# Hybrid attention and convolution transformer block with a gated feed-forward network

A Trainium2 kernel in Tile, and a series of changes to it. Each change is traced through the code, then its result is given.

The float32 operands of the large products are split into an F32R high and low part, and `mm3` accumulates three matmuls per block in a PSUM bank. After attention and convolution, the feed-forward layer runs as `Pair` objects of seven products each, which fill two tiles of `hidden` at a time. The first nine pairs of hidden blocks are turned by `g_steps` into split blocks in `gs_d`, which `fetch_blocks` brings back for the `Group` products that add into `x1`; the other four blocks go through `g_d` and are multiplied in the tail by `gemm_cols`. In the main loop `in_order(True, (T, V, A))` keeps the tensor, vector and scalar engines each in code order, while DMAs and tile slots are ordered by data dependences and by the release of earlier tiles. The tail sums squares per column part into `stf`, takes the reciprocal root and stores `outT`.

## The kernel

This version passes the check below. Parts that the changes do not touch are left out, as marked.

~~~python
import math
from contextlib import ExitStack
from functools import partial
import concourse.bass as bass
import concourse.tile as tile
from concourse import mybir
from concourse.masks import make_identity
from concourse._compat import with_exitstack
F32 = mybir.dt.float32
F32R = mybir.dt.float32r
AF = mybir.ActivationFunctionType
ALU = mybir.AluOpType
AX = mybir.AxisListType
P = 128
S = 1024
D = 1024
KD = D // P
KH = KD // 2
H = 4
DQ = 64
CONV = 31
NCV = 4
DFF = 2816
NFF = DFF // P
EPS = 1e-6
LAM_INIT = 0.8 - 0.6 * math.exp(0.0)
N_BUCKETS = 32
HB = 512
NSLOT = 32
NXS = 7
E2A = 500
NAD = 3
NWV = 2
NXB = 9
WQ = (2, 2)
XA = 2
# ... lines 37 to 41 left out
KS = (5, 6)
QS = (0, 0, 2, 3, 3, 6, 7, 8)
EP = 2
NL = 2
AS = 1
W2 = 6
QL = 1
NCA = 1
NGA = 1
PLAN = [
    "W1 F9 S7,0 S7,1 F5 S6,0 W0 C5 S6,1 N6 N7 F5 S5,0 F4 S5,1 T3,0 T3,1 S4,0 F1 F2 S4,1 T3,2 T3,3 F4 N5 F2 C2 V3 N4 T2,0 S3 F1 T2,1 T2,2 F2 S2 N3 F6 N2 V2 T1,0 F1 Y1,0 T1,1 S1 S0 Y1,1 N0 F4 N1 Y1,2 V1 Y1,3 F5 C4 F1 T0,0 C5 F4 V0 Y0,0 F6 Y0,1 F6 Y0,2 Y0,3 C5 G0 G1",
    "W1 F9 S7,0 S7,1 W0 F5 F2 S6,0 S6,1 F5 N7 S5,0 C1 C1 N6 C3 S5,1 F5 T3,0 T3,1 F2 S4,0 T3,2 S4,1 T3,3 C1 F4 F1 C3 V3 F1 N4 N5 F2 T2,0 S2 T2,1 S3 T2,2 N3 F2 F2 C1 V2 F4 N2 T1,0 S1 T1,1 F1 Y1,0 N1 Y1,1 S0 Y1,2 F4 V1 N0 Y1,3 F5 T0,0 F2 C4 V0 F6 Y0,0 Y0,1 F6 Y0,2 C1 C1 G0 Y0,3 C3 G1",
    "W1 W0 F2 F9 S7,0 S7,1 F5 C1 S6,0 S6,1 N7 F6 N6 C2 S5,0 C2 S5,1 F4 F2 T3,0 T3,1 S4,0 S4,1 F1 T3,2 N5 T3,3 F4 N4 V3 T2,0 C1 F2 S3 T2,1 F2 S2 T2,2 C2 F2 N2 N3 V2 F5 T1,0 S1 T1,1 Y1,0 S0 F1 Y1,1 F1 N1 Y1,2 F3 V1 Y1,3 F5 C1 C4 N0 T0,0 F4 V0 Y0,0 F5 Y0,1 C5 Y0,2 F6 Y0,3 C2 C4 G0 G1 C2",
    "C1 F7 W0 S7,0 S7,1 F6 S6,0 F1 W1 S6,1 N6 F7 N7 S5,0 F3 C4 S5,1 F5 T3,0 T3,1 S4,0 T3,2 S4,1 N5 T3,3 N4 F3 V3 C2 F5 T2,0 T2,1 S3 S2 F1 T2,2 N3 N2 F2 V2 F3 F2 T1,0 S1 Y1,0 T1,1 S0 Y1,1 Y1,2 Y1,3 N0 C2 V1 N1 T0,0 F3 V0 C9 F3 Y0,0 F1 Y0,1 F6 F5 Y0,2 G0 G1 Y0,3",
]
WL = (2, 5, 9)
ORD = "100"
CG = (2, 4)
CO = (1, 2)
OAD = 2
AG = (0, 0, 0, 1, 0, 0, 1, 0, 1, 0, 0, 0, 2, 1, 0, 1)
WS = 2
OCH = False
WA = (0, 0, 0, 0, 4, 4, 5, 5, 7)
AO = (0, 0, 1, 0, 0, 0, 2, 0)
AW = ((1, 0, 0, 1, 0, 7, 3, 0), (0, 0, 0, 0, 0, 0, 0, 0))
NWB = 10
LEAD = 6
LEAD2 = 4
NST = 9
GP = 3
GB = ("A11", "S1", "S2", "S4", "S3", "A12", "A22")
CN = ((4, 0), (5, 0), (5, 1), (6, 0), (7, 0))
A_MAX = 2.0 ** 64 * (1.0 - 2.0 ** -24)
SQ_MAX = 2.0 ** 118 * (1.0 - 2.0 ** -20)
O_BADA = 0
O_N1G = 48
O_N2G = 56
O_FG = 64
O_CB = 72
O_LNG = 76
O_LNB = 80
O_BOC = 84
O_SUBG = 92
O_CW = 93
N_VEC = O_CW + NCV * CONV
@with_exitstack
def tile_hybrid_block(ctx: ExitStack, tc: tile.TileContext, xT, vecs, cvec, lamv, relb, bsel, bmask, jrev,
                      w_ada, w_v, w_in, w_oa, w_oc, w_out, w_fi, w_fo, outT):
    nc = tc.nc
    class Chain:
        def __init__(self):
            self.last = None
        def __call__(self, f, *args, **kw):
            if self.last is None:
                self.last = f(*args, **kw)
            else:
                with tc.issue_after(self.last.ins):
                    self.last = f(*args, **kw)
            return self.last
    class Engine:
        def __init__(self, engine):
            self.engine, self.chain, self.last = engine, None, None
        def __getattr__(self, name):
            return partial(self.run, getattr(self.engine, name))
        def run(self, f, *args, **kw):
            self.last = self.chain(f, *args, **kw) if self.chain else f(*args, **kw)
            return self.last
    V, A, T, G = Engine(nc.vector), Engine(nc.scalar), Engine(nc.tensor), nc.gpsimd
    def in_order(on, engines):
        for e in engines:
            e.chain = Chain() if on else None
    const = ctx.enter_context(tc.tile_pool(name="const", bufs=1))
    wp = ctx.enter_context(tc.tile_pool(name="wp", bufs=2))
    tp = ctx.enter_context(tc.tile_pool(name="tp", bufs=4))
    sp = ctx.enter_context(tc.tile_pool(name="sp", bufs=NSLOT))
    dp = ctx.enter_context(tc.tile_pool(name="dp", bufs=1, space=bass.MemoryType.DRAM))
    def slot(name, dt=F32):
        return sp.tile([P, S], dt, tag="s4", name=name)
    def t2(name, dt=F32):
        return tp.tile([P, HB], dt, tag="t2", name=name)
    def table(name, after):
        with tc.issue_after(after.ins):
            return A.preload_act_table_set(name)
    def ln_exp_table(after):
        return table("natural_log_exp_and_others", after)
    def hf_sl(hf):
        return slice(hf * HB, (hf + 1) * HB)
    def split_hi(dst, src, scale=1.0):
        return A.activation(dst, src, AF.Copy, scale=scale)
    def split(hi, lo, src):
        split_hi(hi, src)
        V.tensor_tensor(out=lo, in0=src, in1=hi.bitcast(F32), op=ALU.subtract)
    def modulate(hi, lo, tmp, x, rstd, scale, shift):
        V.scalar_tensor_tensor(out=tmp, in0=x, scalar=scale, in1=rstd, op0=ALU.mult, op1=ALU.mult)
        A.activation(hi, tmp, AF.Identity, bias=shift)
        V.scalar_tensor_tensor(out=lo, in0=tmp, scalar=shift, in1=hi.bitcast(F32), op0=ALU.add, op1=ALU.subtract)
    class Weights:
        def __init__(self, src, n, name):
            self.src, self.n, self.name = src, n, name
        def load(self):
            self.raw = wp.tile([P, D], F32, tag="wraw", name=f"wr_{self.name}")
            if len(self.src.shape) == 3:
                k = self.src.shape[0]
                nc.sync.dma_start(self.raw[:, :self.n].rearrange("p (a n) -> p a n", a=k),
                                  self.src.rearrange("a p n -> p a n"))
            else:
                nc.sync.dma_start(self.raw[:, :self.n], self.src)
        def high(self):
            self.hi = wp.tile([P, D], F32R, tag="whi", name=f"wh_{self.name}")
            split_hi(self.hi[:, :self.n], self.raw[:, :self.n])
        def low(self):
            self.lo = wp.tile([P, D], F32R, tag="wlo", name=f"wl_{self.name}")
            V.tensor_tensor(out=self.lo[:, :self.n], in0=self.raw[:, :self.n], in1=self.hi.bitcast(F32)[:, :self.n],
                            op=ALU.subtract)
        def all(self):
            self.load()
            self.high()
            self.low()
            return self.hi, self.lo
    def load_w(src, n, name):
        return Weights(src, n, name).all()
    def mm3(out, sh, sl, mh, ml, start, stop, **kw):
        T.matmul(out, sh, mh, start=start, stop=False, **kw)
        T.matmul(out, sh, ml, start=False, stop=False, **kw)
        T.matmul(out, sl, mh, start=False, stop=stop, **kw)
    def gemm_cols(ps, w, acts, cs):
        n = len(acts)
        for k, (ah, al) in enumerate(acts):
            ks = slice(k * P, (k + 1) * P)
            mm3(ps, w[0][:, ks], w[1][:, ks], ah[:, cs], al[:, cs], k == 0, k == n - 1)
    def gemm_half(ps, w, acts, hf):
        gemm_cols(ps, w, acts, hf_sl(hf))
    def sum_squares(st, m, src, n=KD, dve=False, one=False):
        sq = t2("sq")[:, 0:st.shape[-1]]
        if dve:
# ... lines 178 to 188 left out
        return last
    def rstd_from(pss, scale, after=None, new=None):
        if after is not None:
            table("natural_log", after)
        rs = []
        for ps in pss:
            r = (new or t2)("rstd")[:, 0:ps.shape[-1]]
            rs.append(r)
            lns = A.activation(r, ps, AF.Ln, bias=eps, scale=scale)
        with tc.issue_after(lns.ins):
            for r in rs:
                A.activation(r, r, AF.Exp, scale=-0.5)
        return rs
    def col(g, k):
        return cols[:, g * KD + k:g * KD + k + 1]
    def ada_sum(g, k, ch, run=lambda f, *a, **kw: f(*a, **kw)):
        i = g * KD + k
        run(V.tensor_tensor_reduce, out=ch, in0=ch, in1=crow, scale=1.0, scalar=bada[:, i:i + 1], op0=ALU.mult,
            op1=ALU.add, accum_out=col(g, k))
        if g in (1, 4):
            og = (O_N1G if g == 1 else O_N2G) + k
            run(V.tensor_tensor, out=col(g, k), in0=col(g, k), in1=vec[:, og:og + 1], op=ALU.mult)
    ada_todo = [(g, k) for g in (2, 4, 3, 5) for k in range(KD)]
    ada_in = []
    def ada_fetch(pool, tag, bufs=1):
        if len(ada_todo) > KD:
            ch = pool.tile([P, D], F32, tag=tag, name="ada1", bufs=bufs)
            nc.sync.dma_start(ch, w_ada[ada_todo[0]])
            ada_in.append((ada_todo.pop(0), ch, (tag, bufs)))
    def ada_step(pool, n=1, fixed=False):
        for _ in range(n):
            if ada_in:
# ... lines 221 to 228 left out
    def conv_steps(p, n):
# ... lines 230 to 232 left out
        def tap(s):
            return vec[:, cw + CONV - 1 - s:cw + CONV - s]
        for a in range(S - n, -1, -n):
            src = u[p]
            acc = conv_pool[0].tile([P, n], F32, tag=f"cacc{n}", name="cacc", bufs=1)
# ... lines 238 to 260 left out
    GA = 2 * H + 2 * NCV
    vec = const.tile([P, N_VEC], F32, name="vec")
    nc.sync.dma_start(vec, vecs)
    ident = const.tile([P, P], F32, name="ident")
    ones = const.tile([P, P], F32, name="ones")
    G.memset(ones, 1.0)
    make_identity(nc, ident)
    small = const.tile([P, 16], F32, name="small")
# ... lines 269 to 273 left out
    crow = const.tile([P, D], F32, name="crow")
    nc.sync.dma_start(crow[0:1, :], cvec)
    bada = const.tile([P, 6 * KD], F32, name="bada")
# ... lines 277 to 280 left out
    pad = const.tile([P, 16], F32, name="pad")
    G.memset(pad, 0.0)
    cols = const.tile([P, 6 * KD], F32, name="cols")
# ... lines 284 to 290 left out
    psG = ctx.enter_context(tc.tile_pool(name="psG", bufs=2, space=bass.MemoryType.PSUM))
    def bankG(name):
        return psG.tile([P, HB], F32, tag="G", name=name)
    with tc.tile_pool(name="psS", bufs=2, space=bass.MemoryType.PSUM) as psS, \
            tc.tile_pool(name="psT", bufs=2, space=bass.MemoryType.PSUM) as psT:
        def bankT(name):
            return psT.tile([P, HB], F32, tag="T", name=name)
        def rms_stat(get, dve=False):
            ps = bankT("stat")
            for k in range(KD):
                sum_squares(ps, k, get(k), KD, dve and k % 2)
            return rstd_from([ps], 1.0 / D)[0]
        def make_h(k, hf, xf, rstd):
            hs = hf_sl(hf)
            modulate(hhi[k][:, hs], hlo[k][:, hs], xf, xf, rstd, col(1, k), col(0, k))
        def qk_tiles(h):
            return [q_tiles(h)] + k_tiles(h)
        def q_tiles(h):
            return [slot(f"qp{h}{j}", F32R) for j in range(2)]
# ... lines 310 to 315 left out
        def rows(j):
            return slice(j * DQ, (j + 1) * DQ)
# ... lines 318 to 332 left out
        def evac_v(ps, t):
            for h in range(H):
                split_hi(vf[h][:, t * P:(t + 1) * P], ps[:, h * P:(h + 1) * P])
        with tc.tile_pool(name="st", bufs=2) as st:
            def xtile(k, hf):
                t = st.tile([P, HB], F32, tag="xs", name=f"xs{k}", bufs=NXB)
                nc.sync.dma_start(t, xT[k][:, hf_sl(hf)])
                return t
            def ada_load(k):
                adas.append([])
                for g in range(2):
                    ch = st.tile([P, D], F32, tag="ada", name="adac", bufs=NAD)
                    nc.sync.dma_start(ch, w_ada[g, k])
                    adas[k].append(ch)
            def wv_load(k):
                wr = st.tile([P, D], F32, tag="wvr", name="wvr", bufs=NWV)
                nc.sync.dma_start(wr.rearrange("p (a n) -> p a n", a=2), w_v[k:k + 2].rearrange("a p n -> p a n"))
                return wr
            def wv_hi(k):
                wh = slot(f"wvh{k}", F32R)
                act(split_hi, wh, wvr[k // 2])
                wvh.extend([wh[:, 0:HB], wh[:, HB:S]])
                wvs.append(wh)
            def wv_lo(k):
                wl = slot(f"wvl{k}", F32R)
                vec_(V.tensor_tensor, out=wl, in0=wvr[k // 2], in1=wvs[k // 2].bitcast(F32), op=ALU.subtract)
                wvl.extend([wl[:, 0:HB], wl[:, HB:S]])
            def wqk_load():
                for j in range(2):
                    raw = wp.tile([P, D], F32, tag="wraw", name="wqk")
                    nc.sync.dma_start(raw, w_in[j * H])
                    wqr.append(raw)
            def wqk_split(j):
                hi = wp.tile([P, D], F32R, tag="whi", name="wqkh")
                lo = wp.tile([P, D], F32R, tag="wlo", name="wqkl")
# ... lines 368 to 407 left out
            vps = [psS.tile([P, S], F32, tag="S", name="vacc") for _ in range(2)]
            gps = [bankG("g0q"), bankG("g0k")]
            hs = hf_sl(0)
            def xn(k):
                if k < KD:
                    vec_(V.tensor_tensor, out=xs[k], in0=xs[k], in1=r0, op=ALU.mult)
            def lo0(k):
                vec_(V.tensor_tensor, out=hlo[k][:, hs], in0=xs[k], in1=hhi[k].bitcast(F32)[:, hs], op=ALU.subtract)
# ... lines 416 to 466 left out
            vps = [psS.tile([P, S], F32, tag="S", name="vacc") for _ in range(2)]
# ... lines 468 to 480 left out
        wt = ax.enter_context(tc.tile_pool(name="wt", bufs=8))
        Bw = wt.tile([P, H, 2 * P], F32, name="Bw", tag="Bw", bufs=1)
# ... lines 483 to 502 left out
        brow = dp.tile([H, 384], F32, name="brow")
# ... lines 504 to 515 left out
        class Proj:
            def __init__(self, col, begin, evac):
                self.begin, self.evac = begin, evac
                self.w = Weights(w_in[col], D, f"in{col}")
            def step(self, s):
                hf, k = divmod(s, KD)
                if s == 0:
                    self.out = self.begin()
                if k == 0:
                    self.ps = bankG("proj")
                ks = slice(k * P, (k + 1) * P)
                mm3(self.ps, self.w.hi[:, ks], self.w.lo[:, ks], hhi[k][:, hf_sl(hf)], hlo[k][:, hf_sl(hf)],
                    k == 0, k == KD - 1)
                if k == KD - 1:
                    self.evac(self.ps, self.out, hf)
        def copy_half(ps, t, hf):
            A.activation(t[:, hf_sl(hf)], ps, AF.Copy)
        qks = {0: qk}
        gts = {}
        def q_proj(h):
            def begin():
                qks[h] = [q_tiles(h)]
                return qks[h]
            return Proj(h, begin, evac_q)
        def k_proj(h):
            def begin():
                qks[h].extend(k_tiles(h))
                return qks[h]
            return Proj(H + h, begin, evac_k)
        def lin_proj(p):
            def begin():
                u.append(slot(f"u{p}"))
                return u[p]
            return Proj(2 * H + p, begin, copy_half)
        def gate_proj(p):
            def begin():
                gts[p] = wt.tile([P, S], F32, tag="gt", name=f"gt{p}", bufs=1)
                return gts[p]
            return Proj(2 * H + NCV + p, begin, copy_half)
        def ga_proj(m):
            def begin():
                y.append(slot(f"y{m}"))
                return y[m]
            return Proj(GA + m, begin, copy_half)
# ... lines 560 to 579 left out
        class Softmax:
            def __init__(self, h, i, qk):
                self.h, self.i, self.qk, self.n = h, i, qk, (i + 1) * P
                st = tp.tile([P, 16], F32, tag="mn", name="mn", bufs=4)
# ... lines 584 to 601 left out
            def run(self, j):
                mn, w0 = self.mn, self.w0
                if self.n > HB:
                    ps = psS.tile([P, S], F32, tag="S", name="sc")
                    self.scores(j, ps)
                    V.tensor_reduce(out=mn[:, 2 + j:3 + j], in_=ps[:, 0:w0], axis=AX.X, op=ALU.min)
                    e = wt.tile([P, S], F32, tag="e", name="e", bufs=4)
                    self.softmax(j, ps, e)
                    self.es.append(e)
                elif j == 0:
                    pt = psS.tile([P, S], F32, tag="S", name="sc")
                    et = wt.tile([P, S], F32, tag="e", name="e", bufs=4)
# ... lines 614 to 633 left out
        def turn(jp, t, ws):
# ... lines 635 to 645 left out
            th, tl = (wt.tile([P, n], F32R, tag=f"wt{n}", name=nm, bufs=2 if last else 6) for nm in ("wth", "wtl"))
# ... lines 647 to 663 left out
            def __init__(self, h, hf):
                self.af = aT[h][:, hf_sl(hf)]
            def square(self):
                self.sq = t2("asq")
                A.activation(self.sq, self.af, AF.Square, scale=2.0 ** -5)
# ... lines 669 to 675 left out
            def newton(self):
                V.scalar_tensor_tensor(out=self.sq, in0=self.ps, scalar=heps, in1=self.sq, op0=ALU.add, op1=ALU.mult)
                A.activation(self.sq, self.sq, AF.Copy, bias=1.5, scale=-0.5 * self.sc)
            def scale(self):
                V.tensor_tensor(out=self.r, in0=self.r, in1=self.sq, op=ALU.mult)
                V.scalar_tensor_tensor(out=self.r, in0=self.ps, scalar=SQ_MAX, in1=self.r, op0=ALU.is_lt, op1=ALU.mult)
                V.scalar_tensor_tensor(out=self.af, in0=self.af, scalar=g08, in1=self.r, op0=ALU.mult, op1=ALU.mult)
# ... lines 683 to 696 left out
            def F_(n):
                done[0] += n
                n = round(done[0] * nsteps / weight) - done[1]
                done[1] += n
                project(n)
# ... lines 702 to 707 left out
            def S_(i, j=0):
                if j == 0:
                    sm[i] = Softmax(h, i, qk)
                sm[i].run(j)
            def N_(i):
                wf[i] = weights(sm[i].es, sm[i].ls, sm[i].n)
            def T_(jp, *ts):
                for t in ts:
                    tw.setdefault(jp, []).append(turn(jp, t, (wf[2 * jp], wf[2 * jp + 1])))
            def V_(jp):
                av_pair(h, jp, tw[jp], vh, vl)
            def W_(hf):
                split(vh[:, hf_sl(hf)], vl[:, hf_sl(hf)], vf[h][:, hf_sl(hf)])
            def Y_(hf, stage):
                if stage == 0:
                    nm[hf] = Norm(h, hf)
                (nm[hf].square, nm[hf].rsqrt, nm[hf].newton, nm[hf].scale)[stage]()
# ... lines 725 to 745 left out
    with tc.tile_pool(name="ps2", bufs=6, space=bass.MemoryType.PSUM) as ps2, ExitStack() as fxs:
        sxs = ExitStack()
        sx = sxs.enter_context(tc.tile_pool(name="sx", bufs=NXS))
        def xslot(name, dt=F32):
            return sx.tile([P, S], dt, tag="x4", name=name)
        def bank(name):
            return ps2.tile([P, HB], F32, tag="B", name=name)
        conv_pool[0] = sx
        convs.extend(conv_steps(p, S) for p in range(NCA, NCV))
        class ConvNorm:
            def means(self):
                advance(convs, S)
                self.mus = []
                acc = sx.tile([P, S], F32, tag=f"cacc{S}", name="csum", bufs=1)
# ... lines 760 to 781 left out
            def scales(self):
                pvs = [bankG("var") for _ in range(2)]
                for hf in range(2):
                    T.matmul(pvs[hf], ones, self.sqs[hf], start=True, stop=True)
                self.rs = rstd_from(pvs, 1.0 / (NCV * P), self.last)
# ... lines 787 to 799 left out
        def squares():
            cn.squares()
            ada_fetch(sx, f"cacc{S}")
        stages = dict(zip(CN, (cn.means, cn.center, squares, cn.scales, cn.finish)))
        def ga(m, w, low):
            y.append(xslot(f"y{m}"))
            for hf in range(2):
# ... lines 807 to 810 left out
                if hf == 0:
                    low()
                    if m == NGA:
                        split_a(range(AS, H))
        def oa(m0, w, low):
            for i, m in enumerate((m0, m0 + 1)):
                for hf in range(2):
# ... lines 818 to 821 left out
                    if i == 0 and hf == 1:
                        low()
        def gc(m, w, low):
            sgcs.append(slot(f"sgc{m}"))
            for hf in range(2):
# ... lines 827 to 850 left out
        def split_a(hs):
            for h in hs:
                aacts.append((slot(f"ah{h}", F32R), slot(f"al{h}", F32R)))
                split(*aacts[h], aT[h])
# ... lines 855 to 867 left out
        h2acts = []
        def oc(m0, w, low):
            for i, m in enumerate((m0, m0 + 1)):
                yh = slot(f"yh{m}", F32R)
# ... lines 872 to 886 left out
            def __init__(self, hf):
                self.hs = hf_sl(hf)
                self.one = hf == 0
# ... lines 890 to 904 left out
            def scale(self, m):
                x = x1[m][:, self.hs]
                V.scalar_tensor_tensor(out=x, in0=x, scalar=col(4, m), in1=self.r, op0=ALU.mult, op1=ALU.mult)
            def shift(self, m):
                x = x1[m][:, self.hs]
                A.activation(x, x, AF.Identity, bias=col(3, m))
            def apply(self, m):
                self.scale(m)
                self.shift(m)
        norms = [Norm2(hf) for hf in range(2)]
        x1_d = dp.tile([KD, P, S], F32, name="x1_d")
        g_d = dp.tile([NFF, P, S], F32, name="g_d")
        gs_d = dp.tile([NST * 7, P, S], F32R, name="gs_d")
        acts = {}
        fx, ada_last = [], []
        def fslot(name, dt=F32):
            return fx[0].tile([P, S], dt, tag="raw", name=name, bufs=2)
        def act_block(name, j, src):
            t = slot(f"{name}_{j}", F32R)
            acts.setdefault(name, []).append(t)
            split(t[:, :HB], t[:, HB:], src)
        def apply0(m):
            norms[0].apply(m)
            act_block("A11" if m < KH else "A12", m % KH, x1[m][:, :HB])
        def wo(i, w, low):
            hf, m = divmod(i, KD)
            hs = hf_sl(hf)
            if i == 0:
                ada_step(None, len(ada_in), OCH)
                sxs.close()
                fx.append(fxs.enter_context(tc.tile_pool(name="fx", bufs=1)))
# ... lines 936 to 958 left out
        class Pair:
            PRODUCTS = (("A11", "B11", "X"), ("S1", "T1", "Z"), ("S2", "T2", "X"), ("S4", "B22", "Z"),
# ... lines 961 to 967 left out
            def shape(self, ap):
                return ap
            def raw(self, odd):
                if odd:
                    return fx[0].tile([P, D], F32, tag="raw", name="rawu", bufs=2)
                return wp.tile([P, D], F32, tag="wraw", name="rawg")
            def load(self):
                raw = []
                for n in range(2):
                    raw.append(self.raw(self.up))
                    nc.sync.dma_start(raw[n], w_fi[self.f + n + (NFF if self.up else 0)])
                (b11, b21), (b12, b22) = ((t[:, :HB], t[:, HB:]) for t in raw)
                self.b = dict(B11=b11, B21=b21, B12=b12, B22=b22)
            def source(self, name):
                b, n = self.b, self.n
                if name == "T1":
                    self.t = fx[0].tile([P, S], F32, tag="tt", name="tt", bufs=2)
# ... lines 985 to 988 left out
                return b[name]
            def prepare(self, p):
                self.low(self.high(p))
            def high(self, p):
                name = self.PRODUCTS[p][1]
                src = self.b[name] if name in self.b else self.source(name)
                w = self.w[name] = weight_block()
                split_hi(self.shape(w[:, :self.n]), src)
                return w, src
            def low(self, part):
                w, src = part
                n = self.n
                V.tensor_tensor(out=self.shape(w[:, n:2 * n]), in0=src, in1=self.shape(w[:, :n].bitcast(F32)),
                                op=ALU.subtract)
            def blocks(self, name):
                return acts[name]
            def product(self, p, part=None):
                an, bn, x = self.PRODUCTS[p]
                part = part or range(self.n // P)
                if part[0] == 0:
                    self.first = x not in self.banks
                first = self.first
                if first and part[0] == 0:
                    self.banks[x] = bank("f" + x.lower())
                w = self.w[bn]
                for k in part:
                    a = self.blocks(an)[k]
                    ks = slice(k * P, (k + 1) * P)
                    ls = slice(self.n + k * P, self.n + (k + 1) * P)
                    mm3(self.banks[x], w[:, ks], w[:, ls], a[:, :HB], a[:, HB:], first and k == 0,
                        k == self.n // P - 1, skip_group_check=not first)
            def keep(self, name, x):
                self.kept[name] = t2("kept" + name)
                A.activation(self.kept[name], self.banks[x], AF.Copy)
            def out(self, hf, n, x, kept=None):
                sg = hidden[self.f + n] = hidden.get(self.f + n) or slot(f"g{self.f + n}")
                sg, ps = sg[:, hf_sl(hf)], self.banks[x]
                if not self.up:
                    if kept:
                        V.tensor_tensor(out=sg, in0=ps, in1=self.kept[kept], op=ALU.add)
# ... lines 1029 to 1035 left out
            def evacuate(self, p):
                if p == 0:
                    self.keep("a", "X")
                elif p == 1:
                    self.keep("c", "Z")
                elif p == 2:
                    self.keep("b", "X")
                elif p == 3:
                    self.out(0, 1, "Z", "b")
                elif p == 4:
                    self.out(1, 1, "X", "c")
                    self.store(1)
                elif p == 5:
                    self.out(0, 0, "Y", "a")
                else:
                    self.out(1, 0, "X")
                    self.store(0)
            def store(self, n):
                f = self.f + n
                if self.up and f >= 2 * NST:
                    G.dma_start(g_d[f], hidden[f])
        class Group(Pair):
            n = GP * P
            OUT = ((0, 0, "X"), (1, 1, "Z"), (0, 1, "X"), (0, 1, "Z"), (1, 1, "X"), (0, 0, "Y"), (1, 0, "X"))
            def __init__(self, i):
                super().__init__(i)
                self.g, self.m = i // (KD // 2), i % (KD // 2) * 2
            def shape(self, ap):
                return ap.rearrange("p (a n) -> p a n", n=P)
            def load(self):
                b = []
                for n in range(2):
                    raw = self.raw(self.up)
                    c0 = self.g * 2 * self.n
                    nc.sync.dma_start(raw[:, :2 * self.n], w_fo[self.m + n][:, c0:c0 + 2 * self.n])
                    t = raw[:, :2 * self.n].rearrange("p (a h n) -> p h a n", h=2, n=P)
                    b.append((t[:, 0], t[:, 1]))
                (b11, b21), (b12, b22) = b
                self.b = dict(B11=b11, B21=b21, B12=b12, B22=b22)
            def blocks(self, name):
                return gacts[self.g][name]
            def evacuate(self, p):
                hf, n, x = self.OUT[p]
                t = x1[self.m + n][:, hf_sl(hf)]
                V.scalar_tensor_tensor(out=t, in0=self.banks[x], scalar=col(5, self.m + n), in1=t, op0=ALU.mult,
                                       op1=ALU.add)
        def g_steps(i):
            a11, a21 = (hidden[2 * i][:, hf_sl(hf)] for hf in range(2))
            a12, a22 = (hidden[2 * i + 1][:, hf_sl(hf)] for hf in range(2))
            def put(name, src):
                t = slot("gst", F32R)
                split(t[:, :HB], t[:, HB:], src)
                G.dma_start(gs_d[i * 7 + GB.index(name)], t)
            def summed(name, out, x, y, op=ALU.subtract):
                def f():
                    t = out if out is not None else t2("gs1")
                    V.tensor_tensor(out=t, in0=x, in1=y, op=op)
                    put(name, t)
                return f
            return [lambda: put("A12", a12), lambda: put("A22", a22), lambda: put("A11", a11),
                    summed("S1", None, a21, a22, ALU.add), summed("S3", a21, a11, a21), summed("S2", a11, a22, a21),
                    summed("S4", a12, a12, a11)]
        hidden = {}
        pairs = [Pair(i) for i in range(NFF)]
        order = [(pairs[j], p) for p in (0, 5, 1, 2, 3, 4, 6) for j in range(2)]
        order += [(g, p) for g in pairs[2:] for p in range(7)]
        nblock, nfx = [0], [NWB - 4]
        def weight_block():
            n = nblock[0] % (nfx[0] + 4)
            nblock[0] += 1
            if n < nfx[0]:
                return fx[0].tile([P, D], F32R, tag="wb", name="wb", bufs=NWB - 4)
            return wp.tile([P, D], F32R, tag="whi" if n % 2 else "wlo", name="wbp")
        def prepare(n):
            if n < len(order):
                order[n][0].prepare(order[n][1])
        def both(*ns):
            parts = [(order[n][0], order[n][0].high(order[n][1])) for n in ns]
            for g, part in parts:
                g.low(part)
        def staged(*stages):
            for i in range(KH + len(stages) - 1):
                for k, f in enumerate(stages):
                    if 0 <= i - k < KH:
                        f(i - k)
        def new_block(name):
            acts[name] = [None] * KH
        sums1 = {}
        def scale1(j):
            for m in (j, KH + j):
                norms[1].scale(m)
            acts["S1"][j] = slot(f"S1_{j}", F32R)
            t = sums1[j] = two[j % 2].t[:, HB:]
            V.tensor_tensor(out=t, in0=x1[j][:, HB:], in1=x1[KH + j][:, HB:], op=ALU.add)
            A.activation(acts["S1"][j][:, :HB], t, AF.Identity, bias=bsum[:, j:j + 1])
            for m in (j, KH + j):
                norms[1].shift(m)
        def low1(j):
            t = acts["S1"][j]
            V.scalar_tensor_tensor(out=t[:, HB:], in0=sums1[j], scalar=bsum[:, j:j + 1],
                                   in1=t[:, :HB].bitcast(F32), op0=ALU.add, op1=ALU.subtract)
        def high(name, j, src):
            t = acts[name][j] = slot(f"{name}_{j}", F32R)
            split_hi(t[:, :HB], src)
        def low(name, j, src):
            t = acts[name][j]
            V.tensor_tensor(out=t[:, HB:], in0=src, in1=t[:, :HB].bitcast(F32), op=ALU.subtract)
        def sums(j):
            a11, a21, a22 = x1[j][:, :HB], x1[j][:, HB:], x1[KH + j][:, HB:]
            V.tensor_tensor(out=a21, in0=a11, in1=a21, op=ALU.subtract)
            V.tensor_tensor(out=a11, in0=a22, in1=a21, op=ALU.subtract)
            high("S2", j, a11)
        def sum4(j):
            a12 = x1[KH + j][:, :HB]
            V.tensor_tensor(out=a12, in0=a12, in1=x1[j][:, :HB], op=ALU.subtract)
            high("S4", j, a12)
        def blocks(name, get):
            new_block(name)
            staged(lambda j: high(name, j, get(j)), lambda j: low(name, j, get(j)))
        jobs += [(oc, m, Weights(w_oc[m:m + 2], D, f"oc{m}")) for m in range(0, KD, 2)]
        jobs.extend((wo, i, Weights(w_out[i % KD], D, f"wo{i}")) for i in range(2 * KD))
        run(jobs)
        in_order(True, (T, V, A))
        for m in range(WA[KD], KD):
            apply0(m)
        two = pairs[:2]
        V.tensor_tensor(out=bsum, in0=cols[:, 3 * KD:3 * KD + KH], in1=cols[:, 3 * KD + KH:4 * KD], op=ALU.add)
        def products(p):
            for k in range(KH):
                for g in two:
                    g.product(p, (k,))
        def evacuations(p):
            for g in two:
                g.evacuate(p)
        both(6, 7, 8, 9)
        two[0].product(0)
        norms[1].stat()
        two[1].product(0)
        evacuations(0)
        new_block("S1")
        for g in two:
            g.product(5)
        staged(scale1, low1)
        products(1)
        new_block("S2")
        staged(sums, lambda j: low("S2", j, x1[j][:, :HB]))
        evacuations(5)
        evacuations(1)
        products(2)
        new_block("S4")
        staged(sum4, lambda j: low("S4", j, x1[KH + j][:, :HB]))
        evacuations(2)
        products(3)
# ... lines 1189 to 1193 left out
        both(10, 11)
        blocks("S3", lambda j: x1[j][:, HB:])
        evacuations(3)
        for g in two:
            g.product(4)
        both(12, 13)
        blocks("A22", lambda j: x1[KH + j][:, HB:])
        evacuations(4)
        for g in two:
            g.product(6)
        both(14, 15)
        evacuations(6)
        prepare(16)
        nprep = 17
        gacts = {}
        x1 = []
        ORDER = [a for a, b, x in Pair.PRODUCTS]
        wanted = [(g, name, k) for g in range(NST // GP) for name in ORDER for k in range(GP)]
        def fetch_blocks(group, n):
            while n and wanted and wanted[0][0] == group:
                n -= 1
                g, name, k = wanted.pop(0)
                if g == 1 and GP <= GP * ORDER.index(name) + k < GP + NWB - 6:
                    t = fx[0].tile([P, D], F32R, tag="wb", name="gbw", bufs=NWB - 4)
                else:
                    t = slot("gb", F32R)
                nc.gpsimd.dma_start(t, gs_d[(g * GP + k) * 7 + GB.index(name)])
                gacts.setdefault(g, {}).setdefault(name, []).append(t)
        def x1r():
            x1.append(slot(f"x1r{len(x1)}"))
            nc.sync.dma_start(x1[-1], x1_d[len(x1) - 1])
        seq = pairs + [Group(i) for i in range(NST // GP * KD // 2)]
        order += [(g, p) for g in seq[NFF:] for p in range(7)]
        late = g_steps(0)
        for n, (g, p) in enumerate(order):
            if n < 14:
                continue
            i = n // 7
            first = i < NFF
            if p == (1 if first else 3) and i + 2 < len(seq):
                seq[i + 2].load()
            for _ in range(2):
                if nprep < len(order) and nprep <= n + (LEAD if nprep < 7 * NFF else LEAD2):
                    nfx[0] = NWB - 4 if nprep < 7 * NFF else 2
                    prepare(nprep)
                    nprep += 1
            g.product(p)
            if first:
                if g.up and p == 4 and g.i // 2 < NST:
                    late = g_steps(g.i // 2)
                for _ in range(2 if n < 18 else 1):
                    if late:
                        late.pop(0)()
            g.evacuate(p)
            if first:
                if not g.up and p == 5 and ada_todo and g.i >= 4:
                    (c, k), ch = ada_todo.pop(0), slot("ada2")
                    nc.sync.dma_start(ch, w_ada[c, k])
                    ada_last.append((c, k, ch))
                if g.up and p == 2 and ada_last:
                    ada_sum(*ada_last.pop(0))
                if i == NFF - 1:
                    fetch_blocks(0, GP)
                    if p >= 5:
                        x1r()
            else:
                if i < NFF + 4 and len(x1) < KD:
                    x1r()
                if g.m == 2 and p == 0:
                    fetch_blocks(g.g + 1, 7)
                elif g.m == KD - 2:
                    fetch_blocks(g.g + 1, GP)
        in_order(False, (T, V, A))
        def fetch(f):
            raw = slot(f"gl{f}", F32R)
            nc.sync.dma_start(raw.bitcast(F32), g_d[f])
            return raw
        def g_split(f, raw):
            hi = slot(f"gh{f}", F32R)
            split(hi, raw, raw.bitcast(F32))
            return hi, raw
        grp = list(range(2 * NST, NFF))
        n = len(grp)
        raws = [fetch(f) for f in grp]
        g_acts = [g_split(f, raw) for f, raw in zip(grp, raws)]
        wl = []
        for q in range(0, KD, S // (n * P)):
            nm = S // (n * P)
            lo = slot("fol", F32R)
            hi = slot("foh", F32R)
            raw = wp.tile([P, D], F32, tag="wraw", name="for")
            nc.sync.dma_start(raw.rearrange("p (m c) -> p m c", m=nm),
                              w_fo[q:q + nm, :, grp[0] * P:(grp[0] + n) * P].rearrange("m p c -> p m c"))
            split(hi, lo, raw)
            for i in range(nm):
                wl.append((hi[:, i * n * P:(i + 1) * n * P], lo[:, i * n * P:(i + 1) * n * P]))
        parts = (slice(0, HB), slice(HB, HB + HB // 2), slice(HB + HB // 2, S))
        stf, accs, lasts, rest = {}, {}, {}, []
        def fg(m):
            return vec[:, O_FG + m:O_FG + m + 1]
        def weighted(hs, m):
            return hs != parts[-1] or m < KD - 2
        def end(hs, engine):
            sums = [accs[hs]] + (rest if hs == parts[-1] else [])
            for i, t in enumerate(sums):
                T.matmul(stf[hs], ones, t, start=(i == 0), stop=(i == len(sums) - 1))
            r = rstd_from([stf[hs]], 1.0 / D, lasts[hs], fslot)[0]
            for m in range(KD):
                t = x1[m][:, hs]
                if weighted(hs, m):
                    engine.tensor_tensor(out=t, in0=t, in1=r, op=ALU.mult)
                else:
                    V.scalar_tensor_tensor(out=t, in0=t, scalar=fg(m), in1=r, op0=ALU.mult, op1=ALU.mult)
                (nc.scalar if m % 2 and hs == parts[-1] else nc.sync).dma_start(outT[m][:, hs], t)
        for i, hs in enumerate(parts):
            nt = hs.stop - hs.start
            stf[hs] = bankG("stf")[:, 0:nt]
            one = hs != parts[-1]
            for m in range(KD):
                ps = bank("fo")[:, 0:nt]
                gemm_cols(ps, wl[m], g_acts, hs)
                if i and m == EP:
                    end(parts[i - 1], G)
                t = x1[m][:, hs]
                V.scalar_tensor_tensor(out=t, in0=ps, scalar=col(5, m), in1=t, op0=ALU.mult, op1=ALU.add)
                sq = (t2 if m else fslot)("sq")[:, 0:nt]
                if one or m < KD - 1:
                    sqi = A.activation(sq, t, AF.Square)
                else:
                    V.tensor_tensor(out=sq, in0=t, in1=t, op=ALU.mult)
                if m == 0:
                    accs[hs] = sq
                elif one or m < KD - NL:
                    V.tensor_tensor(out=accs[hs], in0=accs[hs], in1=sq, op=ALU.add)
                else:
                    rest.append(sq)
                if m == (KD - 3 if one else KD - 2):
                    lasts[hs] = sqi
                if weighted(hs, m):
                    A.activation(t, t, AF.Copy, scale=fg(m))
        end(parts[-1], V)
def _bias_consts():
    import numpy as np
# ... lines 1337 to 1349 left out
def kernel(x, c, w_ada, b_ada, norm1_g, norm2_g, final_g, w_in, lambda_q1, lambda_k1, lambda_q2, lambda_k2,
# ... lines 1351 to 1355 left out
    def slabs(w):
        k, n = w.shape
        return np.ascontiguousarray(np.transpose(w.reshape(k // P, P, n // P, P), (2, 1, 0, 3))).reshape(n // P, P, k)
    def vcol(v):
        return np.transpose(np.reshape(v, (-1, P)))
# ... lines 1361 to 1374 left out
    named = [
        ("xT", xT), ("vecs", vecs), ("cvec", np.ascontiguousarray(c[0])), ("lamv", lamv), ("relb", np.ascontiguousarray(asn(rel_bias))),
        ("bsel", sel), ("bmask", mask), ("jrev", np.ascontiguousarray(np.eye(P, dtype=np.float32)[::-1])), ("w_ada", wada), ("w_v", wv), ("w_in", wi),
        ("w_oa", slabs(asn(w_o_attn)[0])), ("w_oc", slabs(asn(w_o_conv)[0])), ("w_out", slabs(asn(w_out)[0])),
        ("w_fi", slabs(asn(w_ffn_in)[0])), ("w_fo", slabs(asn(w_ffn_out)[0])),
    ]
    nc = bacc.Bacc("TRN2", target_bir_lowering=False, num_devices=1)
    arrays, args = {}, []
    for n, a in named:
        arrays[f"in_{n}"] = a
        args.append(nc.dram_tensor(f"in_{n}", a.shape, mybir.dt.from_np(a.dtype), kind="ExternalInput").ap())
    out = nc.dram_tensor("out_0_dram", (KD, P, S), F32, kind="ExternalOutput").ap()
    with tile.TileContext(nc) as tc:
        tile_hybrid_block(tc, *args, out)
    r = run_bass_kernel_spmd(nc, [arrays], core_ids=[0])
# ... lines 1390 to 1392 left out
~~~

## The check

Each version is built for the chip and then run in the instruction-level simulator with its race detector on. The run must end, and the outputs must be finite and agree with the reference within bounds. A version can fail by a data race (a PSUM bank conflict among them), a semaphore race, a deadlock, NaN or inf, wrong values, a read of memory that it has not written, or a refusal by the build. The simulator fills memory that was never written with NaN and refuses most reads of bytes that still belong to an earlier tile. Tile gives a tile its slot at its first write; tiles of one tag take their slots in the order in which the code first writes them, while other ready work may be reordered; a deadlock over slots is found when the kernel is built.

## Change 1, to the kernel above

~~~diff
--- before.py
+++ after.py
@@ -68,7 +68,8 @@
 NWB = 10
 LEAD = 6
 LEAD2 = 4
-NST = 9
+STR = range(1, 10)
+NST = len(STR)
 GP = 3
 GB = ("A11", "S1", "S2", "S4", "S3", "A12", "A22")
 CN = ((4, 0), (5, 0), (5, 1), (6, 0), (7, 0))
@@ -1066,7 +1067,7 @@
                 b = []
                 for n in range(2):
                     raw = self.raw(self.up)
-                    c0 = self.g * 2 * self.n
+                    c0 = 2 * P * STR[0] + self.g * 2 * self.n
                     nc.sync.dma_start(raw[:, :2 * self.n], w_fo[self.m + n][:, c0:c0 + 2 * self.n])
                     t = raw[:, :2 * self.n].rearrange("p (a h n) -> p h a n", h=2, n=P)
                     b.append((t[:, 0], t[:, 1]))
@@ -1082,19 +1083,24 @@
         def g_steps(i):
             a11, a21 = (hidden[2 * i][:, hf_sl(hf)] for hf in range(2))
             a12, a22 = (hidden[2 * i + 1][:, hf_sl(hf)] for hf in range(2))
-            def put(name, src):
-                t = slot("gst", F32R)
-                split(t[:, :HB], t[:, HB:], src)
-                G.dma_start(gs_d[i * 7 + GB.index(name)], t)
-            def summed(name, out, x, y, op=ALU.subtract):
+            def step(name, src, x=None, y=None, op=ALU.subtract):
                 def f():
-                    t = out if out is not None else t2("gs1")
-                    V.tensor_tensor(out=t, in0=x, in1=y, op=op)
-                    put(name, t)
+                    t = src
+                    if x is not None:
+                        t = src if src is not None else t2("gs1")
+                        V.tensor_tensor(out=t, in0=x, in1=y, op=op)
+                    if name in ("A11", "S1", "S4"):
+                        b = slot("gst", F32R)
+                    else:
+                        b = fx[0].tile([P, D], F32R, tag="wb", name="gstw", bufs=NWB - 4)
+                    split_hi(b[:, :HB], t)
+                    def rest():
+                        V.tensor_tensor(out=b[:, HB:], in0=t, in1=b[:, :HB].bitcast(F32), op=ALU.subtract)
+                        G.dma_start(gs_d[(i - STR[0]) * 7 + GB.index(name)], b)
+                    return rest
                 return f
-            return [lambda: put("A12", a12), lambda: put("A22", a22), lambda: put("A11", a11),
-                    summed("S1", None, a21, a22, ALU.add), summed("S3", a21, a11, a21), summed("S2", a11, a22, a21),
-                    summed("S4", a12, a12, a11)]
+            return [step("A12", a12), step("A22", a22), step("A11", a11), step("S1", None, a21, a22, ALU.add),
+                    step("S3", a21, a11, a21), step("S2", a11, a22, a21), step("S4", a12, a12, a11)]
         hidden = {}
         pairs = [Pair(i) for i in range(NFF)]
         order = [(pairs[j], p) for p in (0, 5, 1, 2, 3, 4, 6) for j in range(2)]
@@ -1224,7 +1230,7 @@
             nc.sync.dma_start(x1[-1], x1_d[len(x1) - 1])
         seq = pairs + [Group(i) for i in range(NST // GP * KD // 2)]
         order += [(g, p) for g in seq[NFF:] for p in range(7)]
-        late = g_steps(0)
+        late = []
         for n, (g, p) in enumerate(order):
             if n < 14:
                 continue
@@ -1232,19 +1238,21 @@
             first = i < NFF
             if p == (1 if first else 3) and i + 2 < len(seq):
                 seq[i + 2].load()
+            g.product(p)
+            if first and g.up and p == 4 and g.i // 2 in STR:
+                late = g_steps(g.i // 2)
+            lows = []
             for _ in range(2):
-                if nprep < len(order) and nprep <= n + (LEAD if nprep < 7 * NFF else LEAD2):
-                    nfx[0] = NWB - 4 if nprep < 7 * NFF else 2
-                    prepare(nprep)
+                if nprep < len(order) and nprep <= n + (LEAD if n < 16 else LEAD - 1 if nprep < 7 * NFF else LEAD2):
+                    nfx[0] = NWB - 6 if nprep < 7 * NFF else 2
+                    h = order[nprep][0]
+                    lows.append(partial(h.low, h.high(order[nprep][1])))
                     nprep += 1
-            g.product(p)
-            if first:
-                if g.up and p == 4 and g.i // 2 < NST:
-                    late = g_steps(g.i // 2)
-                for _ in range(2 if n < 18 else 1):
-                    if late:
-                        late.pop(0)()
+            if late:
+                lows.append(late.pop(0)())
             g.evacuate(p)
+            for f in lows:
+                f()
             if first:
                 if not g.up and p == 5 and ada_todo and g.i >= 4:
                     (c, k), ch = ada_todo.pop(0), slot("ada2")
@@ -1257,7 +1265,7 @@
                     if p >= 5:
                         x1r()
             else:
-                if i < NFF + 4 and len(x1) < KD:
+                if p in (3, 5) and len(x1) < KD:
                     x1r()
                 if g.m == 2 and p == 0:
                     fetch_blocks(g.g + 1, 7)
@@ -1272,7 +1280,7 @@
             hi = slot(f"gh{f}", F32R)
             split(hi, raw, raw.bitcast(F32))
             return hi, raw
-        grp = list(range(2 * NST, NFF))
+        grp = [f for f in range(NFF) if f // 2 not in STR]
         n = len(grp)
         raws = [fetch(f) for f in grp]
         g_acts = [g_split(f, raw) for f, raw in zip(grp, raws)]
@@ -1282,8 +1290,9 @@
             lo = slot("fol", F32R)
             hi = slot("foh", F32R)
             raw = wp.tile([P, D], F32, tag="wraw", name="for")
-            nc.sync.dma_start(raw.rearrange("p (m c) -> p m c", m=nm),
-                              w_fo[q:q + nm, :, grp[0] * P:(grp[0] + n) * P].rearrange("m p c -> p m c"))
+            for i in range(0, n, 2):
+                nc.sync.dma_start(raw.rearrange("p (m c) -> p m c", m=nm)[:, :, i * P:(i + 2) * P],
+                                  w_fo[q:q + nm, :, grp[i] * P:(grp[i] + 2) * P].rearrange("m p c -> p m c"))
             split(hi, lo, raw)
             for i in range(nm):
                 wl.append((hi[:, i * n * P:(i + 1) * n * P], lo[:, i * n * P:(i + 1) * n * P]))
~~~

The change moves the grouped output products to the pairs in STR, puts some g_steps blocks in wb tiles with deferred low halves, reorders the main loop, and loads tail weights two columns-blocks at a time. Two things are to be checked: whether every g_d block that fetch reads has been written by store, and whether the wb tiles of step and weight_block always find a released slot.

`store` is untouched: it copies `hidden[f]` to `g_d[f]` when `self.up and f >= 2 * NST`. `NST = len(STR)` is 9, so blocks 18 to 21 are written. The reader now uses `grp = [f for f in range(NFF) if f // 2 not in STR]`. With `STR = range(1, 10)` and `NFF` 22, only `f // 2` of 0 and 10 remain, so `grp` is [0, 1, 20, 21]. `raws = [fetch(f) for f in grp]` therefore loads `g_d[0]` and `g_d[1]`, and `store` has skipped both, since 0 and 1 are below 18.

Tag `wb` has `NWB - 4` = 6 slots. With `nfx[0] = NWB - 6`, four of every eight weight blocks use it, and a lead of five leaves at most four of them unread. One `gstw` tile may await its `rest`. Five are held, so a slot comes free.

The break is at `fetch(0)`: it reads a whole block of `g_d` that nothing wrote, meant for `raws`, `g_split` and every tail product. The simulator fills memory that was never written with NaN.

Verdict: it produces NaN or inf.

Result: the version produced NaN or inf.

~~~text
NonfiniteError: g_d_3193 has 131072 nan elements, 100%
~~~

## Change 2, to the kernel above

~~~diff
--- before.py
+++ after.py
@@ -68,7 +68,8 @@
 NWB = 10
 LEAD = 6
 LEAD2 = 4
-NST = 9
+STR = range(1, 10)
+NST = len(STR)
 GP = 3
 GB = ("A11", "S1", "S2", "S4", "S3", "A12", "A22")
 CN = ((4, 0), (5, 0), (5, 1), (6, 0), (7, 0))
@@ -1052,7 +1053,7 @@
                     self.store(0)
             def store(self, n):
                 f = self.f + n
-                if self.up and f >= 2 * NST:
+                if self.up and f // 2 not in STR:
                     G.dma_start(g_d[f], hidden[f])
         class Group(Pair):
             n = GP * P
@@ -1066,7 +1067,7 @@
                 b = []
                 for n in range(2):
                     raw = self.raw(self.up)
-                    c0 = self.g * 2 * self.n
+                    c0 = 2 * P * STR[0] + self.g * 2 * self.n
                     nc.sync.dma_start(raw[:, :2 * self.n], w_fo[self.m + n][:, c0:c0 + 2 * self.n])
                     t = raw[:, :2 * self.n].rearrange("p (a h n) -> p h a n", h=2, n=P)
                     b.append((t[:, 0], t[:, 1]))
@@ -1082,19 +1083,24 @@
         def g_steps(i):
             a11, a21 = (hidden[2 * i][:, hf_sl(hf)] for hf in range(2))
             a12, a22 = (hidden[2 * i + 1][:, hf_sl(hf)] for hf in range(2))
-            def put(name, src):
-                t = slot("gst", F32R)
-                split(t[:, :HB], t[:, HB:], src)
-                G.dma_start(gs_d[i * 7 + GB.index(name)], t)
-            def summed(name, out, x, y, op=ALU.subtract):
+            def step(name, src, x=None, y=None, op=ALU.subtract):
                 def f():
-                    t = out if out is not None else t2("gs1")
-                    V.tensor_tensor(out=t, in0=x, in1=y, op=op)
-                    put(name, t)
+                    t = src
+                    if x is not None:
+                        t = src if src is not None else t2("gs1")
+                        V.tensor_tensor(out=t, in0=x, in1=y, op=op)
+                    if name in ("A11", "S1", "S4"):
+                        b = slot("gst", F32R)
+                    else:
+                        b = fx[0].tile([P, D], F32R, tag="wb", name="gstw", bufs=NWB - 4)
+                    split_hi(b[:, :HB], t)
+                    def rest():
+                        V.tensor_tensor(out=b[:, HB:], in0=t, in1=b[:, :HB].bitcast(F32), op=ALU.subtract)
+                        G.dma_start(gs_d[(i - STR[0]) * 7 + GB.index(name)], b)
+                    return rest
                 return f
-            return [lambda: put("A12", a12), lambda: put("A22", a22), lambda: put("A11", a11),
-                    summed("S1", None, a21, a22, ALU.add), summed("S3", a21, a11, a21), summed("S2", a11, a22, a21),
-                    summed("S4", a12, a12, a11)]
+            return [step("A12", a12), step("A22", a22), step("A11", a11), step("S1", None, a21, a22, ALU.add),
+                    step("S3", a21, a11, a21), step("S2", a11, a22, a21), step("S4", a12, a12, a11)]
         hidden = {}
         pairs = [Pair(i) for i in range(NFF)]
         order = [(pairs[j], p) for p in (0, 5, 1, 2, 3, 4, 6) for j in range(2)]
@@ -1224,7 +1230,7 @@
             nc.sync.dma_start(x1[-1], x1_d[len(x1) - 1])
         seq = pairs + [Group(i) for i in range(NST // GP * KD // 2)]
         order += [(g, p) for g in seq[NFF:] for p in range(7)]
-        late = g_steps(0)
+        late = []
         for n, (g, p) in enumerate(order):
             if n < 14:
                 continue
@@ -1232,19 +1238,21 @@
             first = i < NFF
             if p == (1 if first else 3) and i + 2 < len(seq):
                 seq[i + 2].load()
+            g.product(p)
+            if first and g.up and p == 4 and g.i // 2 in STR:
+                late = g_steps(g.i // 2)
+            lows = []
             for _ in range(2):
-                if nprep < len(order) and nprep <= n + (LEAD if nprep < 7 * NFF else LEAD2):
-                    nfx[0] = NWB - 4 if nprep < 7 * NFF else 2
-                    prepare(nprep)
+                if nprep < len(order) and nprep <= n + (LEAD if n < 16 else LEAD - 1 if nprep < 7 * NFF else LEAD2):
+                    nfx[0] = NWB - 6 if nprep < 7 * NFF else 2
+                    h = order[nprep][0]
+                    lows.append(partial(h.low, h.high(order[nprep][1])))
                     nprep += 1
-            g.product(p)
-            if first:
-                if g.up and p == 4 and g.i // 2 < NST:
-                    late = g_steps(g.i // 2)
-                for _ in range(2 if n < 18 else 1):
-                    if late:
-                        late.pop(0)()
+            if late:
+                lows.append(late.pop(0)())
             g.evacuate(p)
+            for f in lows:
+                f()
             if first:
                 if not g.up and p == 5 and ada_todo and g.i >= 4:
                     (c, k), ch = ada_todo.pop(0), slot("ada2")
@@ -1257,7 +1265,7 @@
                     if p >= 5:
                         x1r()
             else:
-                if i < NFF + 4 and len(x1) < KD:
+                if p in (3, 5) and len(x1) < KD:
                     x1r()
                 if g.m == 2 and p == 0:
                     fetch_blocks(g.g + 1, 7)
@@ -1272,7 +1280,7 @@
             hi = slot(f"gh{f}", F32R)
             split(hi, raw, raw.bitcast(F32))
             return hi, raw
-        grp = list(range(2 * NST, NFF))
+        grp = [f for f in range(NFF) if f // 2 not in STR]
         n = len(grp)
         raws = [fetch(f) for f in grp]
         g_acts = [g_split(f, raw) for f, raw in zip(grp, raws)]
~~~

The change moves the grouped output products to the pairs in STR, selects store and grp by that range, and reworks g_steps and the main loop into high and deferred low parts. Two things are to be checked: whether gstw and weight_block tiles can share the wb slots without a circular wait, and whether the w_fo columns loaded into raw are those of the blocks listed in grp.

Tag `wb` has `NWB - 4` = 6 slots, and `nfx[0] = NWB - 6` sends four of every eight weight blocks there. `g.product(p)` comes before `h.high(...)`, and the lead is five, so at most four `wb` weight blocks await a later product. One `gstw` tile awaits its `rest` in the same iteration. The sixth slot belongs to a tile whose readers all stand earlier in the code, so no circle forms.

`grp` is [0, 1, 20, 21], `n` is 4 and `nm` is 2. The tail still loads `w_fo[q:q + nm, :, grp[0] * P:(grp[0] + n) * P]`, which is columns 0 to 511. `slabs` places hidden block b at columns 128·b, so `raw` holds the rows of blocks 0, 1, 2 and 3.

`gemm_cols` pairs the k-th entry of `g_acts` with `ks = slice(k * P, (k + 1) * P)`. For k 0 and 1 the blocks agree. For k 2 and 3, hidden blocks 20 and 21 meet the rows of blocks 2 and 3, and columns 2560 to 2815 are never loaded. Every output column receives finite but wrong sums.

Verdict: it gives wrong values.

Result: the version gave wrong values.

~~~text
output 0 (1, 1024, 1024): relative error 4.057e-01 (under 2e-2 is asked for); farthest at (0, 61, 148): -2.5477828979492188 for 10.334307670593262
~~~

## Change 3, to the kernel above

~~~diff
--- before.py
+++ after.py
@@ -68,7 +68,8 @@
 NWB = 10
 LEAD = 6
 LEAD2 = 4
-NST = 9
+STR = range(1, 10)
+NST = len(STR)
 GP = 3
 GB = ("A11", "S1", "S2", "S4", "S3", "A12", "A22")
 CN = ((4, 0), (5, 0), (5, 1), (6, 0), (7, 0))
@@ -1052,7 +1053,7 @@
                     self.store(0)
             def store(self, n):
                 f = self.f + n
-                if self.up and f >= 2 * NST:
+                if self.up and f // 2 not in STR:
                     G.dma_start(g_d[f], hidden[f])
         class Group(Pair):
             n = GP * P
@@ -1066,7 +1067,7 @@
                 b = []
                 for n in range(2):
                     raw = self.raw(self.up)
-                    c0 = self.g * 2 * self.n
+                    c0 = 2 * P * STR[0] + self.g * 2 * self.n
                     nc.sync.dma_start(raw[:, :2 * self.n], w_fo[self.m + n][:, c0:c0 + 2 * self.n])
                     t = raw[:, :2 * self.n].rearrange("p (a h n) -> p h a n", h=2, n=P)
                     b.append((t[:, 0], t[:, 1]))
@@ -1082,19 +1083,24 @@
         def g_steps(i):
             a11, a21 = (hidden[2 * i][:, hf_sl(hf)] for hf in range(2))
             a12, a22 = (hidden[2 * i + 1][:, hf_sl(hf)] for hf in range(2))
-            def put(name, src):
-                t = slot("gst", F32R)
-                split(t[:, :HB], t[:, HB:], src)
-                G.dma_start(gs_d[i * 7 + GB.index(name)], t)
-            def summed(name, out, x, y, op=ALU.subtract):
+            def step(name, src, x=None, y=None, op=ALU.subtract):
                 def f():
-                    t = out if out is not None else t2("gs1")
-                    V.tensor_tensor(out=t, in0=x, in1=y, op=op)
-                    put(name, t)
+                    t = src
+                    if x is not None:
+                        t = src if src is not None else t2("gs1")
+                        V.tensor_tensor(out=t, in0=x, in1=y, op=op)
+                    if name in ("A11", "S1", "S4"):
+                        b = slot("gst", F32R)
+                    else:
+                        b = fx[0].tile([P, D], F32R, tag="wb", name="gstw", bufs=NWB - 4)
+                    split_hi(b[:, :HB], t)
+                    def rest():
+                        V.tensor_tensor(out=b[:, HB:], in0=t, in1=b[:, :HB].bitcast(F32), op=ALU.subtract)
+                        G.dma_start(gs_d[(i - STR[0]) * 7 + GB.index(name)], b)
+                    return rest
                 return f
-            return [lambda: put("A12", a12), lambda: put("A22", a22), lambda: put("A11", a11),
-                    summed("S1", None, a21, a22, ALU.add), summed("S3", a21, a11, a21), summed("S2", a11, a22, a21),
-                    summed("S4", a12, a12, a11)]
+            return [step("A12", a12), step("A22", a22), step("A11", a11), step("S1", None, a21, a22, ALU.add),
+                    step("S3", a21, a11, a21), step("S2", a11, a22, a21), step("S4", a12, a12, a11)]
         hidden = {}
         pairs = [Pair(i) for i in range(NFF)]
         order = [(pairs[j], p) for p in (0, 5, 1, 2, 3, 4, 6) for j in range(2)]
@@ -1224,7 +1230,7 @@
             nc.sync.dma_start(x1[-1], x1_d[len(x1) - 1])
         seq = pairs + [Group(i) for i in range(NST // GP * KD // 2)]
         order += [(g, p) for g in seq[NFF:] for p in range(7)]
-        late = g_steps(0)
+        late = []
         for n, (g, p) in enumerate(order):
             if n < 14:
                 continue
@@ -1232,19 +1238,21 @@
             first = i < NFF
             if p == (1 if first else 3) and i + 2 < len(seq):
                 seq[i + 2].load()
+            g.product(p)
+            if first and g.up and p == 4 and g.i // 2 in STR:
+                late = g_steps(g.i // 2)
+            lows = []
             for _ in range(2):
-                if nprep < len(order) and nprep <= n + (LEAD if nprep < 7 * NFF else LEAD2):
-                    nfx[0] = NWB - 4 if nprep < 7 * NFF else 2
-                    prepare(nprep)
+                if nprep < len(order) and nprep <= n + (LEAD if n < 16 else LEAD - 1 if nprep < 7 * NFF else LEAD2):
+                    nfx[0] = NWB - 6 if nprep < 7 * NFF else 2
+                    h = order[nprep][0]
+                    lows.append(partial(h.low, h.high(order[nprep][1])))
                     nprep += 1
-            g.product(p)
-            if first:
-                if g.up and p == 4 and g.i // 2 < NST:
-                    late = g_steps(g.i // 2)
-                for _ in range(2 if n < 18 else 1):
-                    if late:
-                        late.pop(0)()
+            if late:
+                lows.append(late.pop(0)())
             g.evacuate(p)
+            for f in lows:
+                f()
             if first:
                 if not g.up and p == 5 and ada_todo and g.i >= 4:
                     (c, k), ch = ada_todo.pop(0), slot("ada2")
@@ -1257,7 +1265,7 @@
                     if p >= 5:
                         x1r()
             else:
-                if i < NFF + 4 and len(x1) < KD:
+                if p in (3, 5) and len(x1) < KD:
                     x1r()
                 if g.m == 2 and p == 0:
                     fetch_blocks(g.g + 1, 7)
@@ -1272,7 +1280,7 @@
             hi = slot(f"gh{f}", F32R)
             split(hi, raw, raw.bitcast(F32))
             return hi, raw
-        grp = list(range(2 * NST, NFF))
+        grp = [f for f in range(NFF) if f // 2 not in STR]
         n = len(grp)
         raws = [fetch(f) for f in grp]
         g_acts = [g_split(f, raw) for f, raw in zip(grp, raws)]
@@ -1282,8 +1290,9 @@
             lo = slot("fol", F32R)
             hi = slot("foh", F32R)
             raw = wp.tile([P, D], F32, tag="wraw", name="for")
-            nc.sync.dma_start(raw.rearrange("p (m c) -> p m c", m=nm),
-                              w_fo[q:q + nm, :, grp[0] * P:(grp[0] + n) * P].rearrange("m p c -> p m c"))
+            for i in range(0, n, 2):
+                nc.sync.dma_start(raw.rearrange("p (m c) -> p m c", m=nm)[:, :, i * P:(i + 2) * P],
+                                  w_fo[q:q + nm, :, grp[i] * P:(grp[i] + 2) * P].rearrange("m p c -> p m c"))
             split(hi, lo, raw)
             for i in range(nm):
                 wl.append((hi[:, i * n * P:(i + 1) * n * P], lo[:, i * n * P:(i + 1) * n * P]))
~~~

The change moves the grouped output products to the pairs in STR, adapts store, c0, grp and the tail weight loads, and splits g_steps and weight preparation into high and deferred low parts. Two things are to be checked: whether each deferred rest reads t before a later step overwrites it, and whether gstw and weight_block tiles under tag wb always find a released slot.

One entry of `late` runs per iteration, and its `rest` runs in that iteration, after `g.evacuate(p)`. `a12` is read by the `rest` of step 1 and overwritten in step 7; `a11` is read in step 3 and overwritten in step 6; `a21` is overwritten in step 5 and only read afterwards. All these writes and the `rest` reads are on `V`, which is chained in code order. The inputs are ready too: steps 1 to 4 begin in iterations p 4, 5, 6 and the next 0, each after the evacuation that completed `a12`, `a22`, `a11` and `a21`. So every `rest` sees its own `t`.

Tag `wb` has `NWB - 4` = 6 slots. `nfx[0] = NWB - 6` gives it four of every eight weight blocks. `high` follows `g.product(p)` with a lead of five, so at most four await a later product. One `gstw` awaits its `rest`, making five. Any older tile has its product, or its `rest` and DMA, earlier in the code, so in the pair phase the sixth slot is always released without a circle. In the group phase `nfx[0]` is 2 and the lead is four, so at most two unread weight blocks stand beside the four `gbw` tiles, which again fits six.

Verdict: it passes the check.

Result: the version passed the check.

## Change 4, on top of change 3

This one passes the check and is taken as given; a later change starts from it.

~~~diff
--- before.py
+++ after.py
@@ -1053,7 +1053,7 @@
                     self.store(0)
             def store(self, n):
                 f = self.f + n
-                if self.up and f // 2 not in STR:
+                if self.up and f // 2 not in STR and f < NFF - 2:
                     G.dma_start(g_d[f], hidden[f])
         class Group(Pair):
             n = GP * P
@@ -1219,7 +1219,7 @@
             while n and wanted and wanted[0][0] == group:
                 n -= 1
                 g, name, k = wanted.pop(0)
-                if g == 1 and GP <= GP * ORDER.index(name) + k < GP + NWB - 6:
+                if GP * ORDER.index(name) + k in ((2, 3), (3, 4), (5, 6))[g]:
                     t = fx[0].tile([P, D], F32R, tag="wb", name="gbw", bufs=NWB - 4)
                 else:
                     t = slot("gb", F32R)
@@ -1227,7 +1227,8 @@
                 gacts.setdefault(g, {}).setdefault(name, []).append(t)
         def x1r():
             x1.append(slot(f"x1r{len(x1)}"))
-            nc.sync.dma_start(x1[-1], x1_d[len(x1) - 1])
+            with tc.issue_after(T.last.ins):
+                nc.sync.dma_start(x1[-1], x1_d[len(x1) - 1])
         seq = pairs + [Group(i) for i in range(NST // GP * KD // 2)]
         order += [(g, p) for g in seq[NFF:] for p in range(7)]
         late = []
@@ -1260,6 +1261,8 @@
                     ada_last.append((c, k, ch))
                 if g.up and p == 2 and ada_last:
                     ada_sum(*ada_last.pop(0))
+                if i == NFF - 2 and p == 5:
+                    fetch_blocks(0, 4)
                 if i == NFF - 1:
                     fetch_blocks(0, GP)
                     if p >= 5:
@@ -1267,6 +1270,9 @@
             else:
                 if p in (3, 5) and len(x1) < KD:
                     x1r()
+                if i == NFF + 1 and p < 2:
+                    with tc.issue_after(T.last.ins):
+                        G.dma_start(g_d[NFF - 2 + p], hidden[NFF - 2 + p])
                 if g.m == 2 and p == 0:
                     fetch_blocks(g.g + 1, 7)
                 elif g.m == KD - 2:
@@ -1303,10 +1309,10 @@
         def weighted(hs, m):
             return hs != parts[-1] or m < KD - 2
         def end(hs, engine):
-            sums = [accs[hs]] + (rest if hs == parts[-1] else [])
+            sums = rest if hs == parts[-1] else [accs[hs]]
             for i, t in enumerate(sums):
-                T.matmul(stf[hs], ones, t, start=(i == 0), stop=(i == len(sums) - 1))
-            r = rstd_from([stf[hs]], 1.0 / D, lasts[hs], fslot)[0]
+                T.matmul(stf[hs], ones, t, start=(i == 0 and not rest), stop=(i == len(sums) - 1))
+            r = rstd_from([stf[hs]], 1.0 / D, lasts[hs], fslot if hs != parts[-1] else None)[0]
             for m in range(KD):
                 t = x1[m][:, hs]
                 if weighted(hs, m):
@@ -1320,12 +1326,17 @@
             one = hs != parts[-1]
             for m in range(KD):
                 ps = bank("fo")[:, 0:nt]
-                gemm_cols(ps, wl[m], g_acts, hs)
+                for k, (ah, al) in enumerate(g_acts):
+                    ks = slice(k * P, (k + 1) * P)
+                    mm3(ps, wl[m][0][:, ks], wl[m][1][:, ks], ah[:, hs], al[:, hs], k == 0, k == n - 1)
+                    if not one and m == KD - 1 and k == 1:
+                        T.matmul(stf[hs], ones, accs[hs], start=True, stop=False)
                 if i and m == EP:
                     end(parts[i - 1], G)
                 t = x1[m][:, hs]
                 V.scalar_tensor_tensor(out=t, in0=ps, scalar=col(5, m), in1=t, op0=ALU.mult, op1=ALU.add)
-                sq = (t2 if m else fslot)("sq")[:, 0:nt]
+                final = KD - 1 if one else KD - NL - 1
+                sq = t2("sq")[:, 0:nt] if m else bank("acc")[:, 0:nt]
                 if one or m < KD - 1:
                     sqi = A.activation(sq, t, AF.Square)
                 else:
@@ -1333,7 +1344,9 @@
                 if m == 0:
                     accs[hs] = sq
                 elif one or m < KD - NL:
-                    V.tensor_tensor(out=accs[hs], in0=accs[hs], in1=sq, op=ALU.add)
+                    acc = sq if m == final else accs[hs]
+                    V.tensor_tensor(out=acc, in0=accs[hs], in1=sq, op=ALU.add)
+                    accs[hs] = acc
                 else:
                     rest.append(sq)
                 if m == (KD - 3 if one else KD - 2):
~~~

## Change 5, on top of change 3

~~~diff
--- before.py
+++ after.py
@@ -1067,7 +1067,7 @@
                 b = []
                 for n in range(2):
                     raw = self.raw(self.up)
-                    c0 = 2 * P * STR[0] + self.g * 2 * self.n
+                    c0 = self.g * 2 * self.n
                     nc.sync.dma_start(raw[:, :2 * self.n], w_fo[self.m + n][:, c0:c0 + 2 * self.n])
                     t = raw[:, :2 * self.n].rearrange("p (a h n) -> p h a n", h=2, n=P)
                     b.append((t[:, 0], t[:, 1]))
~~~

The change makes Group.load compute c0, its starting column in w_fo, from the group index alone, without the term in STR[0]. Two things are to be checked: whether the slice raw[:, :2 * self.n] that the DMA fills covers all that the views in self.b read, and whether the w_fo rows taken from c0 belong to the same hidden blocks as gacts[self.g].

In `Group`, `n = GP * P` is 384, so the DMA fills `raw[:, :2 * self.n]`, 768 columns. The view `"p (a h n) -> p h a n"` with `h=2` and `n=P` divides the same 768 columns into 3 × 2 × 128, and `t[:, 0]` and `t[:, 1]` are its halves. The last source slice ends at 2 · 768 + 768 = 2304, inside the 2816 columns of `w_fo`. Everything that `self.b` reads has been loaded.

`g_steps(i)` stores at `gs_d[(i - STR[0]) * 7 + GB.index(name)]` with `STR[0]` 1, so row group j holds pair j + 1. `fetch_blocks` reads `(g * GP + k) * 7`, so `gacts[g]` holds pairs 3g + 1 to 3g + 3, which are hidden blocks 6g + 2 to 6g + 7. `slabs` puts block b at columns 128·b. `c0 = self.g * 2 * self.n` is 768·g, the first column of block 6g.

Group 0 thus multiplies hidden blocks 2 to 7 by the rows of blocks 0 to 5, and all three groups are two blocks off. The rows of blocks 18 and 19 are never used. All operands are finite, so the output is simply wrong.

Verdict: it gives wrong values.

Result: the version gave wrong values.

~~~text
output 0 (1, 1024, 1024): relative error 1.228e+00 (under 2e-2 is asked for); farthest at (0, 737, 403): -17.608375549316406 for 20.035890579223633
~~~

## Change 6, on top of change 4

~~~diff
--- before.py
+++ after.py
@@ -1335,8 +1335,7 @@
                     end(parts[i - 1], G)
                 t = x1[m][:, hs]
                 V.scalar_tensor_tensor(out=t, in0=ps, scalar=col(5, m), in1=t, op0=ALU.mult, op1=ALU.add)
-                final = KD - 1 if one else KD - NL - 1
-                sq = t2("sq")[:, 0:nt] if m else bank("acc")[:, 0:nt]
+                sq = (t2 if m else fslot)("sq")[:, 0:nt]
                 if one or m < KD - 1:
                     sqi = A.activation(sq, t, AF.Square)
                 else:
@@ -1344,9 +1343,7 @@
                 if m == 0:
                     accs[hs] = sq
                 elif one or m < KD - NL:
-                    acc = sq if m == final else accs[hs]
-                    V.tensor_tensor(out=acc, in0=accs[hs], in1=sq, op=ALU.add)
-                    accs[hs] = acc
+                    V.tensor_tensor(out=accs[hs], in0=accs[hs], in1=sq, op=ALU.add)
                 else:
                     rest.append(sq)
                 if m == (KD - 3 if one else KD - 2):
~~~

The change takes the first square of each part from fslot instead of a PSUM bank and adds the later squares, but for those kept in `rest`, in place into accs[hs]. Two things are to be checked: whether the two raw slots serve the accs and rstd tiles of successive parts without a circular wait, and whether accs[hs] holds its complete sum when the early T.matmul into stf[hs] reads it.

Tag `raw` has `bufs=2`. Its tiles in the tail are first written in this order: `accs` of part 0, `accs` of part 1, `rstd` of part 0, `accs` of part 2, `rstd` of part 1. The last `rstd` comes from `t2`, since `end` passes `None` there. The third tile needs `accs` of part 0, whose last reader is the matmul into `stf[hs]` that the Ln itself waits for. The fourth needs `rstd` of part 0, read by the eight `G` multiplies issued at `m == EP` of part 1. The fifth needs `accs` of part 1, read by the matmul just ahead of it in `end`. Each release stands earlier in the code than the write that needs it, so no circle closes.

In the last part `accs[hs]` takes the square of m 0 and in-place adds for m 1 to 5, because `KD - NL` is 6. The early matmul stands in the loop of m 7 at k 1, after the add of m 5, and its data dependence makes it wait. It starts `stf[hs]` with six squares; `end` adds the two in `rest`.

Verdict: it passes the check.

Result: the version passed the check.
